# A change to a kernel

A Trainium2 kernel in raw Bass. Each change is traced through the code before it is run; then its result is given, and at the end why.

## The inputs

From the reference program:

~~~python
D_MODEL = 1024
BATCH = 1
SEQ = 512
DEPTH = 2
N_A_LAYERS = DEPTH // 2
N_B_LAYERS = DEPTH - N_A_LAYERS
CHUNK = 128
GMLP_WIDTH = 2 * D_MODEL
GMLP_GROUPS = 16
GMLP_GROUP_DIM = GMLP_WIDTH // GMLP_GROUPS
N_HEADS = 16
HEAD_DIM = D_MODEL // N_HEADS
Q_BLOCK = 128
FFN_HIDDEN = -(-8 * D_MODEL // (3 * 256)) * 256
EPS = 1e-6
DEPTH_2 = 1
D_PLE = 256
M_HEADS = 4
M_QK = 128
M_V = 256
M_WIDTH = M_HEADS * M_V
M_CHUNK = 64
CONV_W = 4
A_HEADS = 8
A_DH = 64
A_WIDTH = A_HEADS * A_DH
IDX_HEADS = 8
IDX_DH = 64
TOPK_MAX = 256
REL_BUCKETS = 32
REL_MAX_DIST = 128
D_MIX = M_WIDTH + A_WIDTH
PROJ_SIZES = [
    M_HEADS * M_QK,
    M_HEADS * M_QK,
    M_WIDTH,
    M_WIDTH,
    M_WIDTH,
    2 * M_HEADS,
    A_WIDTH,
    A_WIDTH,
    A_WIDTH,
    A_WIDTH,
    IDX_HEADS * IDX_DH,
    IDX_DH,
    IDX_HEADS,
]
PROJ_TOTAL = int(sum(PROJ_SIZES))
SPLIT_POINTS = [int(v) for v in np.cumsum(PROJ_SIZES)[:-1]]
_drawn_inputs = setup_inputs
def setup_inputs(seed=0):
    out = dict(first_inputs(seed))
    for name, value in second_inputs(seed + 1).items():
        if name != "x":
            out[name + "_2"] = value
    return out
def setup_inputs(seed=0):
    import zlib
    import numpy as np
    out = dict(_drawn_inputs(seed))
    spreads = {}
    factors = {'pre_mix_g': 2.991,
     'post_ffn_g': 2.735,
     'a_b_in': 8.0,
     'a_ln_g': 8.0,
     'a_ln_b': 48.082,
     'kv_ada_b': 7.92,
     'kv_norm_g': 3.852,
     'k_norm_g': 8.0,
     'b_q_norm_g': 6.575,
     'rel_bias_2': 3.218,
     'm_norm_2': 3.551}
    for name, (base, spread) in spreads.items():
        noise = np.random.default_rng([zlib.crc32(name.encode()), seed]).standard_normal(out[name].shape)
        drawn = base * np.exp(spread * noise) if base else spread * noise
        out[name] = __import__('jax').numpy.asarray(drawn.astype(out[name].dtype))
    for name, factor in factors.items():
        out[name] = (out[name] * factor).astype(out[name].dtype)
    return out
~~~

## The kernel

This version passes the check below. Parts that the changes do not touch are left out, as marked.

~~~python
from contextlib import ExitStack
import numpy as np
import concourse.bass as bass
from concourse import mybir
from concourse.alu_op_type import AluOpType as ALU
F32 = mybir.dt.float32
F32R = mybir.dt.float32r
ACT = mybir.ActivationFunctionType
ds = bass.ds
P = 128
T = 512
NB = T // P
# ... lines 13 to 15 left out
GC = GW // P
F = 2816
FC = F // P
# ... lines 19 to 22 left out
TOPK = 128
DPLE = 256
EPS = 1e-6
NEG = -1e30
TAKEN = -3e38
COLS = 256
KU = 4
# ... lines 30 to 35 stand in the diff
def distance_buckets():
    dist = np.maximum(T - 1 - np.arange(UROW), 0)
    exact = REL_BUCKETS // 2
    ratio = np.maximum(dist, 1).astype(np.float32) / np.float32(exact)
    scale = np.float32(np.log(REL_MAX_DIST / exact))
    large = exact + (np.log(ratio) / scale * np.float32(REL_BUCKETS - exact)).astype(np.int32)
    bucket = np.where(dist < exact, dist, np.minimum(large, REL_BUCKETS - 1))
    return (bucket[None, :] == np.arange(REL_BUCKETS)[:, None]).astype(np.float32)
class Stage:
    def __init__(self, name, iters, kchunks, reader, token_major=False, second=None):
        self.name, self.iters, self.reader, self.token_major = name, iters, reader, token_major
        def units(k):
            return [(a, min(KU, k - a)) for a in range(0, k, KU)]
        self.units = [units(kchunks), units(second or kchunks)]
        self.kchunks = [kchunks, second or kchunks]
        self.per_body = len(self.units[0]) + len(self.units[1])
        self.groups = 2 * iters
STAGES = [
    Stage("mlp_u", 4, DC, "act"), Stage("mlp_v", 4, DC, "dve", True), Stage("mlp_out", 2, GC, "act"),
    Stage("gu0", 11, DC, "dve"), Stage("down0", 2, FC, "act"),
    Stage("k", 2, DC, "act"), Stage("v", 2, DC, "act", True), Stage("q", 2, DC, "act"),
    Stage("gate", 2, DC, "act"), Stage("fox_out", 2, DC, "act"),
    Stage("gu1", 11, DC, "dve"), Stage("down1", 2, FC, "act"),
    Stage("ixq", 1, DC, "act"), Stage("mqk", 2, DC, "act"), Stage("mv", 2, DC, "act", True),
# ... lines 60 to 63 left out
def number_stages():
    unit = group = 0
    count = {"act": 0, "dve": 0}
    for s in STAGES:
        s.unit0, s.group0, s.read0 = unit, group, count[s.reader]
        unit += s.per_body * s.iters
        group += s.groups
        count[s.reader] += s.groups
        assert unit % RING == 0 and group % 2 == 0
    return {s.name: s for s in STAGES}
def build_program(nc, io):
    S = number_stages()
    ctx = ExitStack()
    with ctx:
# ... lines 78 to 87 left out
        K = 1024
        ring_at = cursor[0]
        raw = place("raw", [P, RING, KU, COLS])
        w_lo = place("w_lo", [P, RING, KU, COLS], F32R, at=ring_at)
        w_hi = place("w_hi", [P, RING, KU, COLS], F32R)
        xT = place("xT", [P, DC, T])
        h_at = cursor[0]
        hh = place("hh", [P, DC, T], F32R)
        hl = place("hl", [P, DC, T], F32R)
        y_h = place("y_h", [P, DC, T], at=h_at)
# ... lines 98 to 123 left out
        ada_acc = place("ada_acc", [P, 2, COLS])
# ... lines 125 to 138 left out
        ada_raw = place("ada_raw", [P, 2, KU, COLS], at=ph + 88 * K)
        u = place("u", [P, GC, T], at=ph)
        y_hi = place("y_hi", [P, GC, T], F32R, at=ph)
        y_lo = place("y_lo", [P, GC, T], F32R, at=h_at)
        v = place("v", [P, NB, GW], at=ph + 32 * K)
        ada_first = place("ada_first", [P, ADA_PE, DC, COLS], at=ph)
        ada_next = place("ada_next", [P, ADA_PE - 1, DC, COLS], at=ph + 56 * K)
        x_in = place("x_in", [P, NB, D], at=ph + 32 * K)
        ws_raw = place("ws_raw", [P, 16, P], at=ph + 48 * K)
        y_mlp = place("y_mlp", [P, DC, T], at=ph + 32 * K)
# ... lines 149 to 152 left out
        act_hi = place("act_hi", [P, FC, T], F32R, at=ph)
        act_lo = place("act_lo", [P, FC, T], F32R, at=ph + 44 * K)
# ... lines 155 to 171 left out
        y_fox = place("y_fox", [P, DC, T], at=ph + 32 * K)
# ... lines 173 to 176 left out
        ixq = place("ixq", [P, 4, T], at=ph + 34 * K)
# ... lines 178 to 220 left out
        ada_first_in = [sem(f"ada_first_in{s}") for s in range(ADA_PE)]
        ada_next_in = [sem(f"ada_next_in{s}") for s in range(ADA_PE - 1)]
# ... lines 223 to 231 left out
        sq_summed, rs_ready, std_ready, t_ready, h_hi, h_ready = (sem(n) for n in (
            "sq_summed", "rs_ready", "std_ready", "t_ready", "h_hi", "h_ready"))
        sg_ready, a_hi, act_ready, ws_masked, wst_ps, wst_ready = (sem(n) for n in (
            "sg_ready", "a_hi", "act_ready", "ws_masked", "wst_ps", "wst_ready"))
# ... lines 236 to 262 left out
        def times(eng, n, body, unroll=False):
# ... lines 264 to 266 left out
            else:
                with eng.Fori(0, n) as i:
                    body(i)
        def unit_no(st, i, j, x):
            return st.unit0 + i * st.per_body + (len(st.units[0]) if j else 0) + x
# ... lines 272 to 274 left out
        def load_unit(sp, st, src, i, j, x):
            n, s, (k0, nk) = unit_no(st, i, j, x), slot_of(st, i, j, x), st.units[j][x]
            sp.wait_ge(w_used, n + 1)
            for dst, ap in src(i, j, k0, nk, raw[:, s, 0:nk, :]):
                sp.dma_start(dst, ap).then_inc(landed[s], 16)
        def columns(w, c0, step):
            def src(i, j, k0, nk, dst):
                c = c0 + step * 2 * i + step * j
                return [(dst, w[k0 * P:(k0 + nk) * P, ds(c, COLS)].rearrange("(k p) n -> p k n", p=P))]
            return src
        src_of = {}
        def gu_src(w):
            wv = w.rearrange("(k p) (a f) -> p k a f", p=P, a=2)
            def src(i, j, k0, nk, dst):
                f0 = 256 * i + 128 * j
                return [(dst.rearrange("p k (a f) -> p k a f", a=2)[:, :, a, :], wv[:, k0:k0 + nk, a, ds(f0, P)])
# ... lines 291 to 293 left out
        src_of["mlp_u"], src_of["mlp_v"] = columns(a_w_in, 0, COLS), columns(a_w_in, GW, COLS)
        src_of["mlp_out"] = columns(io["a_w_out"][0], 0, COLS)
        for l in range(2):
            src_of[f"gu{l}"] = gu_src(io["ffn_w_gu"][l])
            src_of[f"down{l}"] = columns(io["ffn_w_down"][l], 0, COLS)
        src_of["k"], src_of["v"] = columns(io["kv_w"], 0, COLS), columns(io["kv_w"], D, COLS)
        src_of["q"], src_of["gate"] = columns(io["b_w_qg"][0], 0, COLS), columns(io["b_w_qg"][0], D, COLS)
        src_of["fox_out"] = columns(io["b_w_o"][0], 0, COLS)
        for name, c0 in (("ixq", O_IXQ), ("mqk", O_MQ), ("mv", O_MV), ("aqk", O_AQ), ("av", O_AV), ("mo", O_MO),
                         ("mz", O_MZ), ("az", O_AZ)):
            src_of[name] = columns(w2, c0, COLS)
        src_of["mix_out"] = columns(io["w_out_2"][0], 0, COLS)
        def ple_src(i, j, k0, nk, dst):
            w = io["w_ple"][0] if j else io["w_ple_gate"][0]
            return [(dst, w[k0 * P:(k0 + nk) * P, ds(256 * i, COLS)].rearrange("(k p) n -> p k n", p=P))]
        src_of["ple"] = ple_src
        for st in STAGES:
            st.dmas = 2 if st.name.startswith("gu") else 1
        total = 0
        for st in STAGES:
            st.landed0 = total
            total += 16 * st.dmas * st.per_body * st.iters // RING
        def landed_value(st, i, j, x):
            at = (len(st.units[0]) if j else 0) + x
# ... lines 318 to 322 left out
        ada_w, kv_ada_w = io["ada_w"], io["kv_ada_w"]
        def ada_round(step):
            return 0 if isinstance(step, int) and step == ADA_PE else step - 2 * ADA_PE + 1
        def ada_load(sp, w, c0, step):
            n = ada_round(step)
            for half in range(2):
                sp.wait_ge(ada_used, 2 * n + half + 1)
                sp.dma_start(ada_raw[:, half], w[half * 512:half * 512 + 512, ds(c0, COLS)].rearrange("(k p) n -> p k n", p=P)) \
                    .then_inc(ada_landed[half], 16)
        def load_group(sp, name, i, j):
            st = S[name]
            for x in range(len(st.units[j])):
                load_unit(sp, st, src_of[name], i, j, x)
        def load_stage(sp, name, ada=None, unroll=False, skip=0):
            st = S[name]
            def group(i, j):
                load_group(sp, name, i, j)
                if ada:
                    ada(i, j)
            def body(i):
                group(i, 0)
                group(i, 1)
            if skip % 2:
                group(skip // 2, 1)
            first = (skip + 1) // 2
            if unroll or st.iters - first <= 1 or st.per_body % RING:
                for i in range(first, st.iters):
                    body(i)
            else:
                with sp.Fori(first, st.iters) as i:
                    body(i)
        CH = {"h0": 0, "y": 8, "h1": 24, "hkv": 32, "h2": 40, "og": 48, "h3": 56, "h4": 64, "mix": 72, "xg": 84, "pt": 92}
# ... lines 355 to 358 left out
        def done(st, i, j):
            return unit_no(st, i, j, len(st.units[j]) - 1) + 1 + RING
# ... lines 361 to 368 left out
        def attention_loop(eng, a, first, step, last):
            first()
            with eng.Fori(1, a["pairs"]) as i:
                step(i, 0)
                step(i, 1)
# ... lines 374 to 399 left out
        def attention_act(act, a):
# ... lines 401 to 423 left out
            def step(i, e):
# ... lines 425 to 430 left out
            with act.Fori(1, a["pairs"] - 1) as i:
                step(i, 0)
                step(i, 1)
# ... lines 434 to 439 left out
        def attention_pe(pe, a):
# ... lines 441 to 451 left out
            def transposes(h, e):
                pe.wait_ge(a["e_ready"], 4 * h + 4)
                for n, (out, blocks) in enumerate(T_BANKS):
# ... lines 455 to 479 left out
            def step(i, e):
# ... lines 481 to 487 left out
            attention_loop(pe, a, first, step, last)
        def attention_dve(dve, a, ending=None):
# ... lines 490 to 517 left out
            def step(i, e):
                h = 2 * i + e
                soft(h, e)
                outputs(h - 2, e)
                copies(h - 1, 1 - e)
            def last(n):
                if ending:
                    ending()
                outputs(n - 2, 0)
# ... lines 527 to 533 stand in the diff
                epilogue(st, i, 0)
                split(eng, st, i + 1, 0)
                epilogue(st, i, 1)
# ... lines 537 to 548 stand in the diff
                act.wait_ge(landed[s], landed_value(st, i, j, x))
                act.activation(w_hi[:, s, 0:nk, :], raw[:, s, 0:nk, :], ACT.Copy).then_inc(w_split_hi, 1)
        def split_lo(pool, st, i, j):
            for x, (_, nk) in enumerate(st.units[j]):
                s = slot_of(st, i, j, x)
                pool.wait_ge(w_split_hi, unit_no(st, i, j, x) + 1)
                pool.tensor_tensor(w_lo[:, s, 0:nk, :], raw[:, s, 0:nk, :], w_hi[:, s, 0:nk, :].bitcast(F32),
                                   ALU.subtract).then_inc(w_split, 1)
        def wait_sums(eng, st, i, j):
            eng.wait_ge(w_used, done(st, i, j))
# ... lines 559 to 563 left out
        def _(sp):
            sp.dma_start(x_in[:], io["x"][0].rearrange("(b p) d -> p b d", p=P)).then_inc(x_landed, 16)
            def whole_step(dst, s, landed_sem):
                sp.dma_start(dst, ada_w[0][:, COLS * s:COLS * (s + 1)].rearrange("(k p) n -> p k n", p=P)).then_inc(landed_sem, 16)
            ada_load(sp, ada_w[0], COLS * ADA_PE, ADA_PE)
            sp.wait_ge(par_in, 16 * 20)
            for s in range(ADA_PE):
                whole_step(ada_first[:, s], s, ada_first_in[s])
                if s + 1 < ADA_PE:
                    whole_step(ada_next[:, s], ADA_PE + 1 + s, ada_next_in[s])
            load_group(sp, "mlp_u", 0, 0)
            load_group(sp, "mlp_u", 0, 1)
            sp.dma_start(ws_raw[:], io["a_w_s"][0].rearrange("g t s -> t g s")).then_inc(ws_in, 16)
            sp.wait_ge(ada_ready, ADA_PE)
# ... lines 578 to 582 left out
            def par(dst, src, s):
                sp.dma_start(dst, src).then_inc(s, 16)
            par(kvbf[:], io["kv_b_f"].rearrange("(h a) -> h a", a=1), gates_in)
            for a in range(2):
                par(bgate[:, a:a + 1], io["b_gate_2"][0, a * MH:(a + 1) * MH].rearrange("(h a) -> h a", a=1), gates_in)
            par(rel[:], io["rel_bias_2"], gates_in)
            for j in range(2):
# ... lines 590 to 601 stand in the diff
            for name in ("v", "q", "gate"):
                load_stage(sp, name)
            sp.wait_ge(fox_d_ready, 1)
            sp.dma_start(io["fox_nd"], gl_f[:, 4, :]).then_inc(fox_nd_out, 16)
            sp.wait_ge(fox_nd_out, 16)
            load_group(sp, "fox_out", 0, 0)
            attention_sp(sp, fx, lambda h: io["fox_nd"][ds(h, 1), :].broadcast_to([P, T]))
            load_stage(sp, "fox_out", skip=1)
            load_stage(sp, "gu1")
            load_stage(sp, "down1")
            load_group(sp, "ixq", 0, 0)
# ... lines 613 to 615 left out
            load_stage(sp, "ixq", skip=1)
            sp.dma_start(one_hot[:], io["one_hot"]).then_inc(one_hot_in, 16)
            for name in ("mqk", "mv", "aqk", "av"):
                load_stage(sp, name)
            sp.wait_ge(row_u_ready, 1)
            sp.dma_start(io["rel_u"], row_u[:].unsqueeze(1).broadcast_to([AH, P, UROW])).then_inc(rel_u_out, 16)
            for name in ("mo", "mz", "az"):
                load_stage(sp, name)
            load_group(sp, "mix_out", 0, 0)
# ... lines 625 to 627 left out
            load_stage(sp, "mix_out", skip=1)
            sp.wait_ge(dx["lg_ready"], 4 * AH + 8)
            sp.dma_start(p_in[:], io["p_2"][0, 0].rearrange("(b p) d -> p b d", p=P)).then_inc(p_landed, 16)
            load_stage(sp, "ple")
# ... lines 632 to 635 left out
        def _(act):
# ... lines 637 to 668 left out
            def hi_chunks(name, n, hi, t0=None, free=None):
                for k in range(n):
                    if free:
                        act.wait_ge(w_used, free(k))
                    c = CH[name] + k
# ... lines 674 to 679 left out
            split_hi(act, S["mlp_u"], 0, 0)
            hi_chunks("h0", DC, hh)
# ... lines 682 to 684 left out
                    col = 4 * i + 2 * j + m
                    ins = act.activation(u[:, ds(col, 1), :], sums(j)[:, m:m + 1, :], ACT.Gelu_apprx_tanh,
                                         bias=par_b[:, ds(88 + col, 1)])
                ins.then_inc(acc_read["act"], 1)
            lead(act, "mlp_u", split_hi, epi_u, "mlp_v")
            def epi_v(st, i, j):
# ... lines 691 to 702 stand in the diff
                    wait_sums(act, st, i, j)
                    for m in range(2):
# ... lines 705 to 712 stand in the diff
            def gu_epilogue(st, i, j):
                wait_sums(act, st, i, j)
# ... lines 715 to 722 stand in the diff
            def head_norm_epilogue(dst, c0):
                def epi(st, i, j):
                    wait_sums(act, st, i, j)
                    c = c0 + 4 * i + 2 * j
                    if c >= 2:
                        act.wait_ge(hs_ps, c)
# ... lines 729 to 743 left out
            lead(act, "k", split_hi, head_norm_epilogue(k_fox, 0), "v", unroll=True)
            act.wait_ge(wf_in, 16)
            act.activation(wf_hi[:], wf_raw[:], ACT.Copy).then_inc(wf_split_hi, 1)
            def tokens_epilogue(dst):
                def epi(st, i, j):
                    wait_sums(act, st, i, j)
                    c = COLS * (2 * i + j)
                    act.activation(dst[:, :, c:c + COLS], sums_tok(j), ACT.Copy).then_inc(acc_read["act"], 1)
                return epi
            lead(act, "v", split_hi, tokens_epilogue(v_fox), "q", unroll=True)
# ... lines 754 to 759 left out
            hi_chunks("h2", DC, hh, free=lambda k: S["q"].unit0 - (k < KU) + RING)
            lead(act, "q", split_hi, head_norm_epilogue(q_fox, 8), "gate", unroll=True)
            def func_epilogue(dst, func):
                def epi(st, i, j):
                    wait_sums(act, st, i, j)
                    t = 4 * i + 2 * j
                    act.activation(dst[:, t:t + 2, :], sums(j), func).then_inc(acc_read["act"], 1)
                return epi
            lead(act, "gate", split_hi, func_epilogue(gate, ACT.Sigmoid), "fox_out", unroll=True)
# ... lines 769 to 782 stand in the diff
            act.activation(xw_hi[:], xw_raw[:], ACT.Copy).then_inc(xw_split_hi, 1)
            hi_chunks("h4", DC, hh)
            def scaled_epilogue(dst, scale):
                def epi(st, i, j):
                    wait_sums(act, st, i, j)
                    t = 4 * i + 2 * j
                    act.activation(dst[:, t:t + 2, :], sums(j), ACT.Copy, scale=scale).then_inc(acc_read["act"], 1)
                return epi
            lead(act, "ixq", split_hi, scaled_epilogue(ixq, 64.0 ** -0.5), "mqk", unroll=True)
# ... lines 792 to 810 left out
            lead(act, "mqk", split_hi, conv_epilogue, "mv", unroll=True)
            lead(act, "mv", split_hi, tokens_epilogue(mv), "aqk", unroll=True)
# ... lines 813 to 817 left out
            lead(act, "aqk", split_hi, aqk_epilogue, "av", unroll=True)
            lead(act, "av", split_hi, tokens_epilogue(av), "mo", unroll=True)
            act.wait_ge(ix_done, 1)
            act.wait_ge(row_u_ready, 1)
            lead(act, "mo", split_hi, func_epilogue(ogate, ACT.Sigmoid), "mz", unroll=True)
# ... lines 823 to 833 left out
            lead(act, "mz", split_hi, mz_epilogue, "az", unroll=True)
# ... lines 835 to 841 left out
            lead(act, "az", split_hi, func_epilogue(az, ACT.Silu), "mix_out", unroll=True)
            act.wait_ge(w_used, S["mix_out"].unit0 + RING)
# ... lines 844 to 872 left out
            def mix_epilogue(st, i, j):
                for m in range(2):
                    k = 4 * i + 2 * j + m
                    act.wait_ge(acc_read["dve"], st.read0 + 2 * i + j + 1 + 2)
                    act.activation(hh[:, k, :], xT[:, k, :], ACT.Copy).then_inc(h_hi, 1)
            lead(act, "mix_out", split_hi, mix_epilogue, "ple", unroll=True)
            hi_chunks("pt", 2, pt_hi, t0=84)
            def ple_epilogue(st, i, j):
                if j == 0:
                    wait_sums(act, st, i, j)
                    if i == 0:
                        act.wait_ge(h_ready, CH["pt"] + 2)
                    act.wait_ge(acc_read["dve"], st.read0 + 2 * i + 2)
                    act.activation(tmp[:, 0:2, :], sums(0), ACT.Sigmoid).then_inc(sg_ready, 1)
            lead(act, "ple", split_hi, ple_epilogue, None, unroll=True)
# ... lines 888 to 893 left out
        def _(pool):
# ... lines 895 to 914 left out
            def lo_chunks(name, n, hi, lo, src=None):
                for k in range(n):
                    c = CH[name] + k
                    pool.wait_ge(h_hi, c + 1)
                    x = tmp[:, c % 4, :] if src is None else src[:, k, :]
                    pool.tensor_tensor(lo[:, k, :], x, hi[:, k, :].bitcast(F32), ALU.subtract).then_inc(h_ready, 1)
            def nothing(st, i, j):
                pass
            split_lo(pool, S["mlp_u"], 0, 0)
            lo_chunks("h0", DC, hh, hl)
# ... lines 925 to 927 left out
            lead(pool, "mlp_u", split_lo, nothing, "mlp_v")
            lead(pool, "mlp_v", split_lo, nothing, "mlp_out")
            lo_chunks("y", GC, y_hi, y_lo)
            lead(pool, "mlp_out", split_lo, nothing, "gu0", unroll=True)
            lo_chunks("h1", DC, hh, hl)
            pool.nop().then_inc(act_ready, 2)
            def gu_epilogue(st, i, j):
                f = 2 * i + j
                pool.wait_ge(a_hi, (FC if st.name == "gu1" else 0) + f + 1)
                pool.tensor_tensor(act_lo[:, ds(f, 1), :], tmp[:, 2 + j:3 + j, :], act_hi[:, ds(f, 1), :].bitcast(F32),
                                   ALU.subtract).then_inc(act_ready, 1)
            lead(pool, "gu0", split_lo, gu_epilogue, "down0")
            lead(pool, "down0", split_lo, nothing, "k", unroll=True)
            lo_chunks("hkv", DC, hh, hl)
# ... lines 942 to 947 left out
            lead(pool, "k", split_lo, nothing, "v", unroll=True)
            pool.wait_ge(wf_split_hi, 1)
            pool.tensor_tensor(wf_lo[:], wf_raw[:], wf_hi[:].bitcast(F32), ALU.subtract).then_inc(wf_split, 1)
            lead(pool, "v", split_lo, nothing, "q", unroll=True)
            lo_chunks("h2", DC, hh, hl)
            lead(pool, "q", split_lo, nothing, "gate", unroll=True)
            lead(pool, "gate", split_lo, nothing, "fox_out", unroll=True)
            attention_pool(pool, fx)
            lo_chunks("og", DC, og_hi, og_lo)
            lead(pool, "fox_out", split_lo, nothing, "gu1", unroll=True)
            lo_chunks("h3", DC, hh, hl)
            lead(pool, "gu1", split_lo, gu_epilogue, "down1")
            lead(pool, "down1", split_lo, nothing, "ixq", unroll=True)
            pool.wait_ge(w_used, S["ixq"].unit0 + RING)
# ... lines 962 to 964 left out
            lo_chunks("h4", DC, hh, hl)
            for name, following in (("ixq", "mqk"), ("mqk", "mv"), ("mv", "aqk"), ("aqk", "av"), ("av", "mo"), ("mo", "mz")):
                lead(pool, name, split_lo, nothing, following, unroll=True)
# ... lines 968 to 972 left out
            lead(pool, "mz", split_lo, mz_epilogue, "az", unroll=True)
            lead(pool, "az", split_lo, nothing, "mix_out", unroll=True)
# ... lines 975 to 977 left out
            def mix_epilogue(st, i, j):
                for m in range(2):
                    k = 4 * i + 2 * j + m
                    pool.wait_ge(h_hi, CH["xg"] + k + 1)
                    pool.tensor_tensor(hl[:, k, :], xT[:, k, :], hh[:, k, :].bitcast(F32), ALU.subtract).then_inc(h_ready, 1)
            lead(pool, "mix_out", split_lo, mix_epilogue, "ple", unroll=True)
            lo_chunks("pt", 2, pt_hi, pt_lo)
            lead(pool, "ple", split_lo, nothing, None, unroll=True)
        @block.tensor
        def _(pe):
            pe.nop().then_inc(w_used, RING)
            def products(out, pairs, first, last, check=False):
                for n, (w, x) in enumerate(pairs):
                    ins = pe.matmul(out, w, x, start=first and n == 0, stop=last and n == len(pairs) - 1, skip_group_check=check)
                return ins
            def gemm(name, hi, lo, ready, ready0, after=None, unroll=False, second=None, before_chunk=None):
                st = S[name]
                before = STAGES[STAGES.index(st) - 1] if st.group0 else None
                def body(i):
                    for j in range(2):
                        pe.wait_ge(acc_read[st.reader], st.read0 + 2 * i + j + 1)
                        if before and before.reader != st.reader:
                            pe.wait_ge(acc_read[before.reader], before.read0 + before.groups + j + 1)
                        a_hi, a_lo, a_ready, a_ready0 = second if second and j else (hi, lo, ready, ready0)
                        kc = st.kchunks[j]
                        for x, (k0, nk) in enumerate(st.units[j]):
                            s = slot_of(st, i, j, x)
                            pe.wait_ge(w_split, unit_no(st, i, j, x) + 1)
                            for kk in range(nk):
                                k = k0 + kk
                                if before_chunk:
                                    before_chunk(i, j, k)
                                pe.wait_ge(a_ready, a_ready0 + k + 1)
                                if st.token_major:
                                    for b in range(NB):
                                        blk = slice(b * P, (b + 1) * P)
                                        wh, wl = w_hi[:, s, kk, :], w_lo[:, s, kk, :]
                                        ins = products(sums_tok(j)[:, b, :], ((a_hi[:, k, blk], wh), (a_hi[:, k, blk], wl), (a_lo[:, k, blk], wh)),
                                                       k == 0 and b % 2 == 0, k == kc - 1, True)
                                else:
                                    for m in range(2):
                                        col = slice(m * P, (m + 1) * P)
                                        wh, wl = w_hi[:, s, kk, col], w_lo[:, s, kk, col]
                                        ins = products(sums(j)[:, m, :], ((wh, a_hi[:, k, :]), (wh, a_lo[:, k, :]), (wl, a_hi[:, k, :])),
                                                       k == 0, k == kc - 1)
                            ins.then_inc(w_used, 1)
                        if after:
                            after(i, j)
                times(pe, st.iters, body, unroll or st.per_body % RING != 0)
            def ada_column(step, par, setup=False):
                n = step - ADA_PE
                pe.wait_ge(ada_ready, n + 1)
                if not setup:
                    pe.wait_ge(ada_col, n + 1)
                elif n >= 2:
                    pe.wait_ge(ada_col, n - 1)
                for m in range(2):
                    ins = pe.matmul(ada_ps[:, 2 * par + m:2 * par + m + 1], ada_acc[:, par, m * P:(m + 1) * P], ones[:, 0:1],
                                    start=True, stop=True)
                ins.then_inc(ada_sum, 1)
# ... lines 1038 to 1058 left out
            for n, r in enumerate((112, 112, 74)):
# ... lines 1060 to 1069 left out
            for s in range(ADA_PE):
# ... lines 1071 to 1075 left out
                if s == ADA_PE - 2:
                    square_sums(0)
            ins.then_inc(ada_first_ps, 1)
            for s in range(ADA_PE, 2 * ADA_PE):
                if s == 2 * ADA_PE - 2:
                    spread(0)
                ada_column(s, s % 2, True)
            gemm("mlp_u", hh, hl, h_ready, CH["h0"], lambda i, j: ada_column(8 + 2 * i + j, j))
# ... lines 1084 to 1096 left out
            gemm("mlp_v", hh, hl, h_ready, CH["h0"], lambda i, j: ada_column(16 + 2 * i + j, j))
# ... lines 1098 to 1102 left out
                if g >= 2:
                    pe.wait_ge(mix_read, g - 1)
                for b in range(NB):
                    ins = pe.matmul(aux[:, g % 2, b * P:(b + 1) * P], v[:, b, g * P:(g + 1) * P], ws_t[:, g, :], start=True, stop=True)
                ins.then_inc(mix_ps, 1)
            def mix_beside(i, j, k):
                if (i, j) == (0, 0) and k + AHEAD < GC:
# ... lines 1110 to 1125 stand in the diff
            spread(4)
            def head_squares(c0):
                def after(i, j):
                    c = c0 + 4 * i + 2 * j
                    for t in ([] if c == c0 else [c - 2, c - 1]) + ([c, c + 1] if c == c0 + 6 else []):
                        pe.wait_ge(hsq_ready, t + 1)
                        if t >= 2:
# ... lines 1133 to 1135 left out
            gemm("k", hh, hl, h_ready, CH["hkv"], head_squares(0), unroll=True)
            def forget_gates(i, j):
                if (i, j) == (1, 0):
                    pe.wait_ge(wf_split, 1)
                    pe.wait_ge(hstd, 8)
                    for k in range(DC):
                        ins = products(aux[:, 0, :], ((wf_hi[:, k, :], hh[:, k, :]), (wf_hi[:, k, :], hl[:, k, :]), (wf_lo[:, k, :], hh[:, k, :])),
                                       k == 0, k == DC - 1)
                    ins.then_inc(f_ps, 1)
            gemm("v", hh, hl, h_ready, CH["hkv"], forget_gates, unroll=True)
            pe.wait_ge(f_read, 1)
            gemm("q", hh, hl, h_ready, CH["h2"], head_squares(8), unroll=True)
            gemm("gate", hh, hl, h_ready, CH["h2"], unroll=True)
# ... lines 1149 to 1161 left out
            to_features(fx["o"], DC, og_ps, t_ready, 0, CH["og"])
            gemm("fox_out", og_hi, og_lo, h_ready, CH["og"], unroll=True)
# ... lines 1164 to 1167 left out
            gemm("gu1", hh, hl, h_ready, CH["h3"])
            gemm("down1", act_hi, act_lo, act_ready, FC + 2, unroll=True)
# ... lines 1170 to 1174 left out
            pe.wait_ge(h_ready, CH["h4"] + DC)
            for n in range(2):
                for k in range(DC):
                    wh, wl = xw_hi[:, k, n * P:(n + 1) * P], xw_lo[:, k, n * P:(n + 1) * P]
                    ins = products(aux[:, n, :], ((wh, hh[:, k, :]), (wh, hl[:, k, :]), (wl, hh[:, k, :])), k == 0, k == DC - 1)
            for b in range(NB):
                blk = slice(b * P, (b + 1) * P)
                for k in range(DC):
                    wh, wl = xw_hi[:, k, 256:264], xw_lo[:, k, 256:264]
                    ins = products(ms[:, b * IH:(b + 1) * IH], ((hh[:, k, blk], wh), (hh[:, k, blk], wl), (hl[:, k, blk], wh)),
                                   k == 0, k == DC - 1)
            ins.then_inc(xw_ps, 1)
            gemm("ixq", hh, hl, h_ready, CH["h4"], unroll=True)
            pe.wait_ge(xw_read, 1)
            pe.wait_ge(acc_read["act"], S["mqk"].read0 + 2)
            for n in range(3 * IH):
# ... lines 1191 to 1194 left out
                pe.matmul(aux[:, n % 2, 0:WIDTH[b]], ixq[half, h // 2, b * P:(b + 1) * P], ixk[half, 0:WIDTH[b]],
                          start=True, stop=True).then_inc(ix_ps, 1)
            gemm("mqk", hh, hl, h_ready, CH["h4"], unroll=True)
# ... lines 1198 to 1202 left out
            gemm("mv", hh, hl, h_ready, CH["h4"], unroll=True)
            gemm("aqk", hh, hl, h_ready, CH["h4"], unroll=True)
            gemm("av", hh, hl, h_ready, CH["h4"], unroll=True)
            gemm("mo", hh, hl, h_ready, CH["h4"], unroll=True)
            gemm("mz", hh, hl, h_ready, CH["h4"], unroll=True)
# ... lines 1208 to 1211 left out
            for n, src in enumerate((sq[0:MH, 0, :], gate_row[0:MH, :])):
# ... lines 1213 to 1222 left out
            gemm("az", hh, hl, h_ready, CH["h4"], unroll=True)
            pe.wait_ge(acc_read["act"], S["az"].read0 + S["az"].groups + 2)
# ... lines 1225 to 1253 left out
            to_features(hm, 8, mix_t, t_ready, 0, CH["mix"], lambda k, b: m_diag[:, k * P // MV * NB + b, :])
            to_features(dx["o"], 4, mix_t, t_ready, 8, CH["mix"] + 8)
            gemm("mix_out", mix_hi, mix_lo, h_ready, CH["mix"])
# ... lines 1257 to 1261 left out
            gemm("ple", hh, hl, h_ready, CH["xg"], second=(pt_hi, pt_lo, h_ready, CH["pt"]))
# ... lines 1263 to 1272 left out
        def _(dve):
            dve.nop().then_inc(acc_read["dve"], 2)
            dve.nop().then_inc(ada_used, 2)
            def ada_step(step, par, finish=True, direct=None):
                n = step - ADA_PE
                if finish:
                    ada_finish(step - 2, par, n)
                for half in range(2):
                    dve.drain()
                    if direct is None:
                        dve.wait_ge(ada_landed[half], 16 * ada_round(step) + 16)
                    elif half == 0:
                        dve.wait_ge(ada_next_in[direct], 16)
                    for kk in range(KU):
                        k = half * KU + kk
                        w = ada_raw[:, half, kk, :] if direct is None else ada_next[:, direct, k, :]
                        if k == 0:
                            ins = dve.tensor_scalar(ada_acc[:, par, :], w, c_act[:, k:k + 1], None, ALU.mult)
                        else:
                            if kk:
                                dve.drain()
                            ins = dve.scalar_tensor_tensor(ada_acc[:, par, :], w, c_act[:, k:k + 1], ada_acc[:, par, :], ALU.mult, ALU.add)
                    if direct is None:
                        ins.then_inc(ada_used, 1)
                dve.drain().then_inc(ada_ready, 1)
            def ada_finish(step, par, summed):
                dve.wait_ge(ada_sum, summed)
                dve.tensor_tensor(mod[:, ds(2 * step, 2)], ada_ps[:, 2 * par:2 * par + 2], par_a[:, ds(2 * step, 2)], ALU.add) \
                    .then_inc(ada_col, 1)
# ... lines 1302 to 1310 left out
            def free_tmp(c):
                if c >= 4:
                    dve.wait_ge(h_ready, c - 3)
            def normed(name, gain, scale=None, shift=None):
# ... lines 1315 to 1319 left out
                for k in range(0, DC, 2):
                    for m in range(2):
                        c = CH[name] + k + m
# ... lines 1323 to 1325 left out
                    for m in range(2):
                        c = CH[name] + k + m
# ... lines 1328 to 1330 left out
            def add_squares(ev, k0=0, n=DC):
                for k in range(k0, k0 + n):
                    dve.wait_ge(sq_ready, 8 * ev + k + 1)
                    if k:
                        dve.tensor_tensor(sq_acc[:], sq_acc[:], sq[:, k % 2, :], ALU.add)
                    else:
                        dve.tensor_copy(sq_acc[:], sq[:, 0, :])
                    dve.drain().then_inc(sq_added, 1)
# ... lines 1339 to 1348 left out
            for n, (dst, r) in enumerate(((par_a, 112), (par_b, 112), (par_c, 74))):
# ... lines 1350 to 1356 left out
            for s in range(ADA_PE, 2 * ADA_PE):
                if s == 2 * ADA_PE - 2:
                    invert(0)
                ada_step(s, s % 2, s >= ADA_PE + 2, s - ADA_PE - 1 if s > ADA_PE else None)
            for s in (2 * ADA_PE - 2, 2 * ADA_PE - 1):
                ada_finish(s, s % 2, ADA_PE)
            dve.wait_ge(ada_first_ps, 1)
            dve.tensor_tensor(mod[:, 0:2 * ADA_PE], bank(0)[:, 0:2 * ADA_PE], par_a[:, 0:2 * ADA_PE], ALU.add)
# ... lines 1365 to 1367 left out
            def u_body(i):
                for j in range(2):
                    ada_step(8 + 2 * i + j, j)
            times(dve, S["mlp_u"].iters, u_body)
# ... lines 1372 to 1385 left out
            st = S["mlp_v"]
            def v_body(i):
                for j in range(2):
                    ada_step(16 + 2 * i + j, j)
                    wait_sums(dve, st, i, j)
                    c = COLS * (2 * i + j)
                    dve.tensor_tensor(v[:, :, ds(c, COLS)], sums_tok(j), b_in[:, ds(c, COLS)].unsqueeze(1).broadcast_to([P, NB, COLS]),
# ... lines 1393 to 1395 left out
                    for b in range(NB):
                        dve.bn_stats(stats[:, b, ds(2 * i + j, 1), :].rearrange("p a s -> p (a s)"),
                                     v[:, b, ds(c, COLS)])
            times(dve, st.iters, v_body)
# ... lines 1400 to 1411 left out
            for g0 in range(0, GC, 2):
                for g in (g0, g0 + 1):
                    c = CH["y"] + g
                    free_tmp(c)
                    dve.wait_ge(mix_ps, g + 1)
                    dve.scalar_tensor_tensor(tmp[:, c % 4, :].rearrange("p (b t) -> p b t", b=NB), aux[:, g % 2, :].rearrange("p (b t) -> p b t", b=NB),
                                             par_c[:, 34 + g:35 + g], q_bias[:, g:g + 1, :].broadcast_to([P, NB, P]),
                                             ALU.mult, ALU.add).then_inc(mix_read, 1)
                dve.drain()
# ... lines 1421 to 1430 stand in the diff
            normed("h1", par_b[:, 32:40], mod[:, 32:40], mod[:, 24:32])
            def feed_forward(name, l, ada=None):
                st = S[name]
                def body(i):
                    for j in range(2):
                        if ada is not None:
                            ada_step(ada + 2 * i + j, j)
                        wait_sums(dve, st, i, j)
                        f = 2 * i + j
                        dve.wait_ge(sg_ready, l * FC + f + 1)
                        dve.wait_ge(act_ready, l * FC + f + 1)
                        dve.tensor_tensor(tmp[:, 2 + j, :], sums(j)[:, 1, :], tmp[:, j, :], ALU.mult).then_inc(acc_read["dve"], 1)
# ... lines 1443 to 1455 stand in the diff
            normed("hkv", par_b[:, 64:72], mod[:, 56:64], mod[:, 48:56])
            def head_norm(dst, gain, c0):
                for k in range(DC):
                    c = c0 + k
                    dve.wait_ge(hstd, c + 1)
                    dve.reciprocal(tmp[:, c % 2, :], tmp[:, c % 2, :])
                    dve.drain()
# ... lines 1463 to 1484 left out
            for k in range(DC):
                c = CH["og"] + k
# ... lines 1487 to 1489 left out
            add_squares(5)
            inverse_deviation(5)
            add_normed(y_fox, par_b[:, 24:32], mod[:, 80:88])
            inverse_deviation(6)
            normed("h3", par_b[:, 40:48], mod[:, 96:104], mod[:, 88:96])
            feed_forward("gu1", 1)
            add_squares(7)
            inverse_deviation(7)
            add_normed(y_h, par_b[:, 56:64], mod[:, 104:112])
# ... lines 1499 to 1614 left out
            for k in range(12):
                c = CH["mix"] + k
# ... lines 1617 to 1623 left out
            st = S["mix_out"]
            for i in range(st.iters):
# ... lines 1626 to 1629 left out
            for k in range(2):
                dve.wait_ge(p_t, k + 1)
                c = CH["pt"] + k
                free_tmp(c)
                dve.tensor_copy(tmp[:, c % 4, :], aux[:, k, :]).then_inc(t_ready, 1)
            st = S["ple"]
            for i in range(st.iters):
                dve.wait_ge(sg_ready, 2 * FC + i + 1)
# ... lines 1638 to 1651 left out
INPUTS = ["x", "c", "ada_w", "ada_b", "pre_mix_g", "post_mix_g", "pre_ffn_g", "post_ffn_g", "ffn_w_gu", "ffn_w_down", "a_w_in",
          "a_b_in", "a_ln_g", "a_ln_b", "a_w_s", "a_b_s", "a_w_out", "kv_ada_w", "kv_ada_b", "kv_norm_g", "kv_w", "kv_b_f",
          "k_norm_g", "b_w_qg", "b_q_norm_g", "b_w_o", "p_2", "w_in_2", "b_gate_2", "conv_w_2", "w_out_2", "norm_in_2",
          "m_norm_2", "rel_bias_2", "w_ple_2", "w_ple_gate_2", "norm_final_2"]
def kernel(**inputs):
# ... lines 1657 to 1665 left out
    io["out"] = nc.dram_tensor("out", (1, T, D), F32, kind="ExternalOutput").ap()
    io["fox_nd"] = nc.dram_tensor("fox_nd", (NH, T), F32, kind="Internal").ap()
    io["rel_u"] = nc.dram_tensor("rel_u", (AH, P, UROW), F32, kind="Internal").ap()
# ... lines 1669 to 1671 left out
~~~

## The check

Each version is built for the chip and then run in the instruction-level simulator with its race detector on. The run must end, and the outputs must be finite and agree with the reference within bounds. A version can fail by a data race, a semaphore race, a deadlock, NaN or inf, wrong values, a read of memory that it has not written, or a refusal by the build. The simulator fills memory that was never written with NaN and refuses most reads of bytes that still belong to an earlier tile.

## Change 1, to the kernel above

~~~diff
--- before.py
+++ after.py
@@ -30,6 +30,8 @@
 RING = 4
 REL_BUCKETS, REL_MAX_DIST = 32, 128
 ADA_PE = 4
+ADA_STEPS = 56
+DOWN_STEP, DOWN_FROM, DOWN_EVERY = 46, 24, 6
 UROW = 640
 O_MQ, O_MV, O_MO, O_MZ = 0, 1024, 2048, 3072
 O_IF, O_AQ, O_AV, O_AZ, O_IXQ, O_IXK, O_IXW = 4096, 4104, 5128, 5640, 6152, 6664, 6728
@@ -527,7 +529,7 @@
                 copies(n - 1, 1)
                 outputs(n - 1, 1)
             attention_loop(dve, a, first, step, last)
-        def lead(eng, name, split, epilogue, following, unroll=False, late=False):
+        def lead(eng, name, split, epilogue, following, unroll=False):
             st = S[name]
             def body(i):
                 split(eng, st, i, 1)
@@ -537,12 +539,9 @@
             times(eng, st.iters - 1, body, unroll or st.per_body % RING != 0)
             split(eng, st, st.iters - 1, 1)
             epilogue(st, st.iters - 1, 0)
-            if late:
-                epilogue(st, st.iters - 1, 1)
             if following:
                 split(eng, S[following], 0, 0)
-            if not late:
-                epilogue(st, st.iters - 1, 1)
+            epilogue(st, st.iters - 1, 1)
         def split_hi(act, st, i, j):
             for x, (_, nk) in enumerate(st.units[j]):
                 s = slot_of(st, i, j, x)
@@ -590,12 +589,22 @@
                 ada_load(sp, ada_w[0], COLS * (8 + j), 8 + j)
             load_stage(sp, "mlp_u", lambda i, j: ada_load(sp, ada_w[0], COLS * (8 + 2 * i + j), 8 + 2 * i + j), skip=2)
             load_stage(sp, "mlp_v", lambda i, j: ada_load(sp, ada_w[0], COLS * (16 + 2 * i + j), 16 + 2 * i + j))
-            def two_kv(i, j):
-                for a in range(2):
-                    ada_load(sp, kv_ada_w, COLS * (4 * i + 2 * j + a), 24 + 4 * i + 2 * j + a)
-            load_stage(sp, "mlp_out", two_kv)
-            load_stage(sp, "gu0", lambda i, j: ada_load(sp, ada_w[1], COLS * (2 * i + j), 32 + 2 * i + j))
-            load_stage(sp, "down0", lambda i, j: ada_load(sp, ada_w[1], COLS * (22 + j), 54 + j) if i == 0 else None, unroll=True)
+            load_stage(sp, "mlp_out")
+            KV0, KV1 = 24, 32
+            for i in range((KV1 - KV0) // 2):
+                for j in range(2):
+                    load_group(sp, "gu0", i, j)
+                    ada_load(sp, kv_ada_w, COLS * (2 * i + j), KV0 + 2 * i + j)
+            def layer1(i, j):
+                ada_load(sp, ada_w[1], COLS * (KV0 - KV1 + 2 * i + j), KV0 + 2 * i + j)
+            load_stage(sp, "gu0", layer1, skip=KV1 - KV0)
+            st, step = S["down0"], DOWN_STEP
+            for g in range(st.groups):
+                for x, (k0, nk) in enumerate(st.units[g % 2]):
+                    load_unit(sp, st, src_of["down0"], g // 2, g % 2, x)
+                    if step < ADA_STEPS and g * FC + k0 + nk >= DOWN_FROM - KU + DOWN_EVERY * (step - DOWN_STEP):
+                        ada_load(sp, ada_w[1], COLS * (step - KV1), step)
+                        step += 1
             load_stage(sp, "k")
             sp.wait_ge(wf_zero, 1)
             sp.dma_start(wf_raw[:, :, 0:NH], io["kv_w"][:, 2 * D:2 * D + NH].rearrange("(k p) n -> p k n", p=P)).then_inc(wf_in, 16)
@@ -691,12 +700,13 @@
                 act.wait_ge(v_added, 2 * i + j + 1)
                 part = v[:, :, ds(COLS * (2 * i + j), COLS)]
                 act.activation(part, part, ACT.Gelu_apprx_tanh).then_inc(v_gelu, 1)
-            lead(act, "mlp_v", split_hi, epi_v, "mlp_out", late=True)
+            lead(act, "mlp_v", split_hi, epi_v, None)
             act.wait_ge(ln_moments, 1)
             act.activation(small[:, 0:NB], moments[:, :, 1], ACT.Sqrt, bias=eps[:]).then_inc(ln_std, 1)
             act.wait_ge(ln_ready, 1)
             for b in range(NB // 2, NB):
                 act.activation(v[:, b, :], v[:, b, :], ACT.Identity, bias=ln_shift[:, b:b + 1], scale=small[:, 4 + b:5 + b]).then_inc(v_norm_act, 1)
+            split_hi(act, S["mlp_out"], 0, 0)
             hi_chunks("y", GC, y_hi)
             def output_epilogue(ev, y):
                 def epi(st, i, j):
@@ -705,8 +715,9 @@
                         square(ev, 4 * i + 2 * j + m, sums(j)[:, m, :])
                     act.activation(y[:, 4 * i + 2 * j:4 * i + 2 * j + 2, :], sums(j), ACT.Copy).then_inc(acc_read["act"], 1)
                 return epi
-            lead(act, "mlp_out", split_hi, output_epilogue(1, y_mlp), "gu0", unroll=True, late=True)
+            lead(act, "mlp_out", split_hi, output_epilogue(1, y_mlp), None, unroll=True)
             deviation(1)
+            split_hi(act, S["gu0"], 0, 0)
             squares_of_x(2, 8)
             deviation(2)
             hi_chunks("h1", DC, hh)
@@ -715,8 +726,9 @@
                 act.wait_ge(acc_read["dve"], st.read0 + 2 * i + j + 1)
                 act.activation(tmp[:, j, :], sums(j)[:, 0, :], ACT.Silu).then_inc(sg_ready, 1)
             lead(act, "gu0", split_hi, gu_epilogue, "down0")
-            lead(act, "down0", split_hi, output_epilogue(3, y_h), "k", unroll=True, late=True)
+            lead(act, "down0", split_hi, output_epilogue(3, y_h), None, unroll=True)
             deviation(3)
+            split_hi(act, S["k"], 0, 0)
             squares_of_x(4, 16)
             deviation(4)
             hi_chunks("hkv", DC, hh)
@@ -769,14 +781,16 @@
             act.wait_ge(kq_ready, 16)
             attention_act(act, fx)
             hi_chunks("og", DC, og_hi)
-            lead(act, "fox_out", split_hi, output_epilogue(5, y_fox), "gu1", unroll=True, late=True)
+            lead(act, "fox_out", split_hi, output_epilogue(5, y_fox), None, unroll=True)
             deviation(5)
+            split_hi(act, S["gu1"], 0, 0)
             squares_of_x(6, 24)
             deviation(6)
             hi_chunks("h3", DC, hh)
             lead(act, "gu1", split_hi, gu_epilogue, "down1")
-            lead(act, "down1", split_hi, output_epilogue(7, y_h), "ixq", unroll=True, late=True)
+            lead(act, "down1", split_hi, output_epilogue(7, y_h), None, unroll=True)
             deviation(7)
+            split_hi(act, S["ixq"], 0, 0)
             squares_of_x(8, 32)
             deviation(8)
             act.wait_ge(xw_in, 16 * 5)
@@ -1110,16 +1124,17 @@
                     mix_tokens(k + AHEAD)
             for g in range(AHEAD):
                 mix_tokens(g)
-            def kv_columns(i, j):
-                for a in range(2):
-                    ada_column(24 + 4 * i + 2 * j + a, a)
-            gemm("mlp_out", y_hi, y_lo, h_ready, CH["y"], kv_columns, unroll=True, before_chunk=mix_beside)
+            gemm("mlp_out", y_hi, y_lo, h_ready, CH["y"], unroll=True, before_chunk=mix_beside)
             square_sums(1)
             spread(1)
             square_sums(2)
             spread(2)
-            gemm("gu0", hh, hl, h_ready, CH["h1"], lambda i, j: ada_column(32 + 2 * i + j, j))
-            gemm("down0", act_hi, act_lo, act_ready, 2, lambda i, j: ada_column(54 + j, j) if i == 0 else None, unroll=True)
+            gemm("gu0", hh, hl, h_ready, CH["h1"], lambda i, j: ada_column(24 + 2 * i + j, j))
+            def last_columns(i, j, k):
+                n, off = divmod((2 * i + j) * FC + k - DOWN_FROM, DOWN_EVERY)
+                if off == 0 and 0 <= n < ADA_STEPS - DOWN_STEP:
+                    ada_column(DOWN_STEP + n, n % 2)
+            gemm("down0", act_hi, act_lo, act_ready, 2, unroll=True, before_chunk=last_columns)
             square_sums(3)
             spread(3)
             square_sums(4)
@@ -1421,10 +1436,7 @@
                 for g in (g0, g0 + 1):
                     c = CH["y"] + g
                     dve.tensor_tensor(tmp[:, c % 4, :], tmp[:, c % 4, :], u[:, g, :], ALU.mult).then_inc(t_ready, 1)
-            for s in range(8):
-                ada_step(24 + s, s % 2)
-                if s % 2:
-                    add_squares(1, s - 1, 2)
+            add_squares(1)
             inverse_deviation(1)
             add_normed(y_mlp, par_b[:, 16:24], mod[:, 16:24])
             inverse_deviation(2)
@@ -1443,13 +1455,15 @@
                         dve.drain()
                         dve.tensor_copy(act_hi[:, ds(f, 1), :], tmp[:, 2 + j:3 + j, :]).then_inc(a_hi, 1)
                 times(dve, st.iters, body)
-            feed_forward("gu0", 0, 32)
+            feed_forward("gu0", 0, 24)
+            for s in range(DOWN_STEP, ADA_STEPS):
+                ada_step(s, s % 2)
+                if s in (49, 53, 55):
+                    add_squares(3, {49: 0, 53: 2, 55: 4}[s], 2)
+            add_squares(3, 6, 2)
             for s in (54, 55):
-                ada_step(s, s % 2)
-            for s in (54, 55):
-                ada_finish(s, s % 2, 56 - ADA_PE)
+                ada_finish(s, s % 2, ADA_STEPS - ADA_PE)
             dve.drain()
-            add_squares(3)
             inverse_deviation(3)
             add_normed(y_h, par_b[:, 48:56], mod[:, 40:48])
             inverse_deviation(4)
~~~

### Trace

1. Hunks in order.
 - Constants ADA_STEPS, DOWN_STEP=46, DOWN_FROM=24 and DOWN_EVERY=6 are added.
 - `lead` loses `late`; every former late call on ACT now gets following None, with a separate `split_hi` later.
 - SP: modulation loads 24..31 move from mlp_out into gu0, 32..45 into the rest of gu0, and 46..55 into down0. This touches ada_raw, ada_used and ada_landed.
 - PE: `kv_columns` goes; columns 24..45 follow the gu0 groups and 46..55 sit inside down0 through `before_chunk`. This touches ada_ps, ada_sum, ada_ready and ada_col.
 - DVE: `add_squares(1)` runs whole, gu0 carries steps from 24, and down0 carries steps 46..55 interleaved with `add_squares(3, ...)`.

2. SP indices in gu0. The first loop has i=0..3 and j=0,1: steps 24..31, kv columns 0..7 times 256, which is 2048 wide. Then `load_stage(..., skip=8)` gives first=4 and `Fori(4, 11)`, with per_body 4, a multiple of RING. `layer1` at i=4, j=0 gives step 32, column 0; at i=10, j=1 it gives step 45, column 13*256. The offset holds a negative constant, but i>=4 keeps the value at zero or above. Every gu0 group is loaded once.

3. SP in down0. FC=22 gives unit ends 4,8,12,16,20,22 per group. The threshold is 20+6*(step-46). Loads fall after global ends 20 (46), 26 (47), 34 (48), 38 (49), 44 (50), 52 (51), 56 (52), 64 (53), 70 (54) and 74 (55). All ten are issued. The last column is 23*256, ending at 6144. The `if` issues at most one load per unit, and no threshold is missed.

4. PE columns in down0. `divmod(g*22+k-24, 6)` places step 46 at chunk 24, 47 at 30, 48 at 36, 49 at 42, 50 at 48, 51 at 54, 52 at 60, 53 at 66, 54 at 72 and 55 at 78. All lie below 88. `unroll=True` makes i and j integers. Parity n%2 equals step%2, since 46 is even, and DVE uses `s % 2`.

5. Counts. After ada_step(s) with s>=8, ada_ready and ada_col both stand at s-3. Setup gives ada_col 4, and steps 8 and 9 finish 6 and 7 again. The column waits are n+1=s-3. `ada_finish` in step s waits for ada_sum s-4, meaning column s-1 is done. Step 24 waits for 20, given by column 23 at the end of mlp_v. The final finishes wait for 52, which is columns 4..55. No number is skipped or repeated.

6. ada_used and ada_raw. Step 24 is round 17: the waits are 35 and 36, and DVE after step 23 has given 2+34=36. Step 25 needs 37 and 38, from step 24. Step 46 (round 39) needs 79 and 80, and step 45 leaves 80. Each half has one DMA in flight, on its own semaphore, so the Trainium skill's warning about two DMAs sharing one count (the page on DMA bandwidth and descriptors) does not apply. ada_raw occupies ph+88K..96K, while act_lo ends at ph+88K, so the activations of gu0 and down0 stay clear.

7. Can SP block with PE in down0? Load s waits for step s-1, whose DVE part waits for column s-2 at chunk 12+6(s-46). Load s is issued only after chunk 20+6(s-46), so those weights are already loaded. Load 48 (end 34) needs column 46 at chunk 24; load 55 (end 74) needs column 53 at chunk 66. Conversely, column s at chunk 24+6n comes after the unit whose load precedes load s. Column 53 at chunk 66 needs load 53 after end 64, and column 54 at 72 needs load 54 after end 70. No cycle.

8. Can the interleaved squares block? ACT runs split(0,1), epi(0,0), split(1,0), epi(0,1), split(1,1), epi(1,0), epi(1,1).
 - Splitting six units in a four-slot ring makes ACT wait until PE has used unit 1 of that group. For group 2 that means passing chunk 51, and so column 50. DVE step 50 follows `add_squares(3, 0, 2)`, which needs squares 0 and 1 from epi(0,0), already done.
 - For group 3, PE must pass chunk 73, and so columns 53 and 54. Step 54 follows the adding of squares 2 and 3, which come from epi(0,1), before split(1,1). PE's acc_read wait for group 3 needs groups 0 and 1 read, also done.
 - Squares 4 and 5 are added after step 55, and column 55 at chunk 78 depends on none of them.
 
 The placement (49, 53, 55) holds without a cycle.

9. Handover from gu0 to down0. ACT splits all six units of down0 group 0 before epi(10,1). Unit 5's load sits behind load 46, which needs step 45. Step 45 precedes DVE's wait_sums(10,1) and needs load 45, column 44 and the (10,0) epilogue, all reachable. PE's first two down0 units need act_ready only for f up to 7. Closed.

10. Moved splits. Pool still splits the following stage's first group before its lo_chunks and waits for w_split_hi, now given after the v normalisation or `deviation`. Do those wait on Pool? The printed ACT work waits on ln_moments and ln_ready, or on PE's square sums after the finished gemm. The DVE lines between are left out, but Pool has no printed producer there, and PE's next gemm comes after spread(ev). Removing `late` leaves no printed caller with that argument.

11. Does a column's start=True inside down0's open sums disturb them? The Trainium skill's PSUM page states that the flag clears a whole 2 KiB bank, and that two engines in one bank and quadrant collide. The declaration of ada_ps is left out. In the passing gu0 and mlp_u, DVE's `ada_finish` reads ada_ps while PE may be filling sums of either parity, which a shared bank would have exposed. PE also issues mix matmuls beside open sums in mlp_out.

12. `add_squares(3, 6, 2)` now precedes `ada_finish` of 54 and 55, so PE's square_sums(3) may run while DVE reads ada_ps. Is that bank shared? In setup, `invert(0)` releases spread(0) just before `ada_step(6)` reads ada_ps, and ACT's deviation(0) is not ordered with column 4 in the printed lines. Sharing would already collide in the second case. Those helpers' destinations are left out, so this remains an inference.

13. Moved mod reads. `normed("h1")` reads mod 24:40, steps 12..19, finished by step 21. add_normed(y_h) reads 40:48, steps 20..23, now finished by steps 24 and 25 in gu0. hkv reads 48:64, steps 24..31, finished in gu0. Columns 108:112 are finished before the drain. Everything is written before its first read.

14. Weighing. Counts, ring order and data order all close. The riskiest new access is DVE's late read of ada_ps beside PE's square sums, supported by ACT's `deviation(0)` beside column 4 in setup. Next is the column wait inside down0, closed by the load threshold `DOWN_FROM - KU`. The forecast is a pass.

Verdict before the run: it passes the check (chance of passing: 86 in 100).

### Result

The version passed the check.

## Why change 1 passed

A near version deadlocked:

~~~text
DeadlockException: Deadlock detected!
simulate(): machine quiescent with 19 timeline(s) still parked — deadlock:
  core 0 I-12843: parked on SemWait { wait: SyncWait { sync_type: semaphore, id: 149, ant_name: Some("sg_ready"), wait_mode: sem_ge_reg, wait_value: None, wait_reg: Some("DVE_tmp_12840") }, receive_overhead_ns: 11 }
  core 0 I-1864: parked on SemWait { wait: SyncWait { sync_type: semaphore, id: 100, ant_name: Some("w_landed0"), wait_mode: sem_ge_imm, wait_value: Some(576), wait_reg: None }, receive_overhead_ns: 8 }
[cut]
~~~

From that version to this one:

~~~diff
--- before.py
+++ after.py
@@ -32,4 +32,5 @@
 ADA_PE = 4
 ADA_STEPS = 56
+DOWN_STEP, DOWN_FROM, DOWN_EVERY = 46, 24, 6
 UROW = 640
 O_MQ, O_MV, O_MO, O_MZ = 0, 1024, 2048, 3072
@@ -598,12 +599,11 @@
                 ada_load(sp, ada_w[1], COLS * (KV0 - KV1 + 2 * i + j), KV0 + 2 * i + j)
             load_stage(sp, "gu0", layer1, skip=KV1 - KV0)
-            st, step = S["down0"], KV0 + S["gu0"].groups
-            for i in range(st.iters):
-                for j in range(2):
-                    for x in range(len(st.units[j])):
-                        load_unit(sp, st, src_of["down0"], i, j, x)
-                        if x % 2 and step < ADA_STEPS:
-                            ada_load(sp, ada_w[1], COLS * (step - KV1), step)
-                            step += 1
+            st, step = S["down0"], DOWN_STEP
+            for g in range(st.groups):
+                for x, (k0, nk) in enumerate(st.units[g % 2]):
+                    load_unit(sp, st, src_of["down0"], g // 2, g % 2, x)
+                    if step < ADA_STEPS and g * FC + k0 + nk >= DOWN_FROM - KU + DOWN_EVERY * (step - DOWN_STEP):
+                        ada_load(sp, ada_w[1], COLS * (step - KV1), step)
+                        step += 1
             load_stage(sp, "k")
             sp.wait_ge(wf_zero, 1)
@@ -1132,7 +1132,7 @@
             gemm("gu0", hh, hl, h_ready, CH["h1"], lambda i, j: ada_column(24 + 2 * i + j, j))
             def last_columns(i, j, k):
-                c = (2 * i + j) * FC + k
-                if c % 8 == 7 and 46 + c // 8 < ADA_STEPS:
-                    ada_column(46 + c // 8, c // 8 % 2)
+                n, off = divmod((2 * i + j) * FC + k - DOWN_FROM, DOWN_EVERY)
+                if off == 0 and 0 <= n < ADA_STEPS - DOWN_STEP:
+                    ada_column(DOWN_STEP + n, n % 2)
             gemm("down0", act_hi, act_lo, act_ready, 2, unroll=True, before_chunk=last_columns)
             square_sums(3)
@@ -1457,8 +1457,8 @@
                 times(dve, st.iters, body)
             feed_forward("gu0", 0, 24)
-            for s in range(46, ADA_STEPS):
+            for s in range(DOWN_STEP, ADA_STEPS):
                 ada_step(s, s % 2)
-                if s % 3 == 0:
-                    add_squares(3, 2 * (s - 48) // 3, 2)
+                if s in (49, 53, 55):
+                    add_squares(3, {49: 0, 53: 2, 55: 4}[s], 2)
             add_squares(3, 6, 2)
             for s in (54, 55):
~~~

The place most likely to break is the turn from gu0 to down0. ACT runs `split_hi` over all six units of down0 group 0 before `epilogue(st, st.iters - 1, 1)`, which gives DVE the last `sg_ready` of gu0. DVE reaches step 46 only after that. So nothing those six units need may depend on step 46.

In this version it does not. Load 46 follows chunk 20 and waits only for step 45. Load 47 follows chunk 26, in group 1. Column 46 stands at chunk 24, so `DOWN_FROM` = 24 clears the 22 chunks of group 0.

The near version loaded after every odd `x`. Load 47 then stood before unit 4 and waited for `ada_used` from step 46. The message fits. For slot 0, the stages before down0 add 64+64+64+352 = 544, unit 0 makes 560, and unit 4 makes 576, the value of the parked `w_landed0` wait. The `sg_ready` wait uses a DVE register, as in gu0's loop. The ring is ACT on unit 4, SP on step 46, DVE on ACT. Its column 46 at chunk 7, inside unit 1, closed a second ring, because unit 5 needs unit 1 used.

The rule comes from the code: each queue issues in order and blocks at its waits.

On a chip. No chip run of this version is shown, and a pass in the simulator leaves that open.

The trace in hindsight. The forecast was right. Step 9 decided it: "Unit 5's load sits behind load 46, which needs step 45".

Step 8 is false where it says "passing chunk 51, and so column 50". Load 53 (after chunk 64) precedes group 2's unit 5 and needs step 52, hence column 51 at chunk 54. It still closes, because squares 2 and 3 are added only after step 53. The near version added them after step 51, with load 53 before unit 4 of group 2, which likely closes another ring (its run stopped before reaching it).

Steps 10 and 12 rested on left-out lines, and step 11 on the unseen place of `ada_ps`. The pass settles those doubts for the simulator only.

To carry over. When loads and their consuming steps are interleaved into a ring-fed stage, check that no unit which an engine must split before releasing the previous stage sits behind a load or column that needs a step after that release. Repeat this at each group where an epilogue feeds a step.
